# A change to a kernel

A Trainium2 kernel in raw Bass. Each change is traced through the code before it is run; then its result is given, and at the end why.

## The inputs

From the reference program:

~~~python
D_MODEL = 1024
BATCH = 1
SEQ = 1024
DEPTH = 1
DEC_BATCH = 8
DEC_SEQ = 8
PAST_LEN = 8192
PAGE_SIZE = 128
HEAD_DIM = 64
N_HEADS_A = D_MODEL // 128
WIDTH_A = N_HEADS_A * HEAD_DIM
WIDTH_B = D_MODEL - WIDTH_A
MIX_WIDTH = WIDTH_A + WIDTH_B
DILATED_BRANCHES = ((128, 1), (512, 4), (2048, 16))
WIN_MAX = 2048
CONV_WIDTH = 31
D_FF = 2816
N_MEM = 256
N_HEADS_X = 4
HEAD_DIM_X = D_MODEL // N_HEADS_X
EPS = 1e-6
kernel_name = 'hybrid_dilated_conformer_decoder_step'
_drawn_inputs = setup_inputs
def setup_inputs(seed: int = 0) -> dict:
    key = jax.random.key(seed)
    ks = iter(jax.random.split(key, 48))
    nrm = lambda shape, scale: jax.random.normal(next(ks), shape, jnp.float32) * scale
    gain = lambda shape: 1.0 + nrm(shape, 0.02)
    w_buf = min(WIN_MAX, PAST_LEN)
    L = DEPTH
    return {
        'x_prompt': nrm((BATCH, SEQ, D_MODEL), 1.0),
        'x_sample': nrm((DEC_BATCH, DEC_SEQ, D_MODEL), 1.0),
        'mem_prompt': nrm((BATCH, N_MEM, D_MODEL), 1.0),
        'cache_win_k': nrm((L, DEC_BATCH, w_buf, N_HEADS_A, HEAD_DIM), 1.0),
        'cache_win_v': nrm((L, DEC_BATCH, w_buf, N_HEADS_A, HEAD_DIM), 1.0),
        'cache_conv': nrm((L, DEC_BATCH, CONV_WIDTH - 1, WIDTH_B), 0.5),
        'cache_mem_k': nrm((L, DEC_BATCH, N_MEM, N_HEADS_X, HEAD_DIM_X), 1.0),
        'cache_mem_v': nrm((L, DEC_BATCH, N_MEM, N_HEADS_X, HEAD_DIM_X), 1.0),
        'ffn1_norm': gain((L, D_MODEL)),
        'ffn1_gate': nrm((L, D_MODEL, D_FF), D_MODEL ** -0.5),
        'ffn1_up': nrm((L, D_MODEL, D_FF), D_MODEL ** -0.5),
        'ffn1_down': nrm((L, D_FF, D_MODEL), D_FF ** -0.5),
        'mix_norm': gain((L, D_MODEL)),
        'w_in': nrm((L, D_MODEL, 3 * WIDTH_A + 2 * WIDTH_B), D_MODEL ** -0.5),
        'conv_w': nrm((L, CONV_WIDTH, WIDTH_B), CONV_WIDTH ** -0.5),
        'conv_b': nrm((L, WIDTH_B), 0.02),
        'conv_ln_g': gain((L, WIDTH_B)),
        'conv_ln_b': nrm((L, WIDTH_B), 0.02),
        'w_out': nrm((L, MIX_WIDTH, D_MODEL), MIX_WIDTH ** -0.5),
        'xattn_norm': gain((L, D_MODEL)),
        'mem_norm': gain((L, D_MODEL)),
        'w_cq': nrm((L, D_MODEL, N_HEADS_X * HEAD_DIM_X), D_MODEL ** -0.5),
        'w_ck': nrm((L, D_MODEL, N_HEADS_X * HEAD_DIM_X), D_MODEL ** -0.5),
        'w_cv': nrm((L, D_MODEL, N_HEADS_X * HEAD_DIM_X), D_MODEL ** -0.5),
        'w_co': nrm((L, N_HEADS_X * HEAD_DIM_X, D_MODEL), (N_HEADS_X * HEAD_DIM_X) ** -0.5),
        'ffn2_norm': gain((L, D_MODEL)),
        'ffn2_gate': nrm((L, D_MODEL, D_FF), D_MODEL ** -0.5),
        'ffn2_up': nrm((L, D_MODEL, D_FF), D_MODEL ** -0.5),
        'ffn2_down': nrm((L, D_FF, D_MODEL), D_FF ** -0.5),
        'final_norm': gain((D_MODEL,)),
    }
def setup_inputs(seed=0):
    import zlib
    import numpy as np
    out = dict(_drawn_inputs(seed))
    spreads = {}
    factors = {'ffn1_norm': 6.81,
     'mix_norm': 2.694,
     'conv_b': 3.682,
     'conv_ln_g': 50.52,
     'conv_ln_b': 59.304,
     'xattn_norm': 23.089,
     'mem_norm': 8.644,
     'ffn2_norm': 26.368,
     'final_norm': 25.104,
     'cache_win_k': 2.756,
     'cache_win_v': 3.339}
    for name, (base, spread) in spreads.items():
        noise = np.random.default_rng([zlib.crc32(name.encode()), seed]).standard_normal(out[name].shape)
        drawn = base * np.exp(spread * noise) if base else spread * noise
        out[name] = __import__('jax').numpy.asarray(drawn.astype(out[name].dtype))
    for name, factor in factors.items():
        out[name] = (out[name] * factor).astype(out[name].dtype)
    return out
~~~

## The kernel

This version passes the check below. Parts that the changes do not touch are left out, as marked.

~~~python
from collections import defaultdict
from contextlib import ExitStack
import concourse.bass as bass
import numpy as np
from concourse import mybir
F32 = mybir.dt.float32
F32R = mybir.dt.float32r
ALU = mybir.AluOpType
ACT = mybir.ActivationFunctionType
AX = mybir.AxisListType
P = 128
D = 1024
KT = D // P
SEQ, NB, TS = 1024, 8, 8
TSAMP = NB * TS
T = SEQ + TSAMP
CHUNKS = [(0, 384), (384, 384), (768, T - 768)]
NC = len(CHUNKS)
DFF = 2816
FG = DFF // (2 * P)
H, HD = 8, 64
WA = H * HD
CT = WA // P
CONVW = 31
# ... lines 25 to 33 left out
QT = SEQ // P
MT = NMEM // P
SLOTS = 4
# ... lines 37 to 42 left out
DIL = 4
# ... lines 44 to 46 left out
FAR = P // DIL
BW = FAR * (QT - 2) + 2 * P
# ... lines 49 to 77 left out
def decoder_layer(nc, I, O):
    ctx = ExitStack()
    def sem(name):
        return ctx.enter_context(nc.semaphore(name))
    def alloc(stack, name, shape, dt=F32):
        return stack.enter_context(nc.sbuf_tensor(name, shape, dt))
    z = nc.dram_tensor("z_scratch", (20 * P, T), F32).ap()
    zx = nc.dram_tensor("zx_scratch", (KT * P, T), F32).ap()
    mix = nc.dram_tensor("mix_scratch", (KT * P, T), F32).ap()
# ... lines 87 to 92 left out
    ident = alloc(ctx, "ident", [P, P])
    ones = alloc(ctx, "ones", [P, P])
    vecs = alloc(ctx, "vecs", [P, 61])
# ... lines 96 to 98 left out
    V_CB, V_LG, V_LB = 48, 52, 56
# ... lines 100 to 105 left out
    with ExitStack() as g:
# ... lines 107 to 149 left out
        with ExitStack() as f:
            Us = alloc(f, "Us", [P, CT, NB, PAD + TS])
            U = alloc(f, "U", [P, CT, T])
            ya = alloc(f, "ya", [P, CT, T])
            with ExitStack() as q:
                cc_in = alloc(q, "cc_in", [4 * PAD, 2, WA])
            stage3 = alloc(f, "stage3", [P, 2, T])
            with ExitStack() as q:
# ... lines 158 to 160 left out
            with ExitStack() as q:
                tapped = alloc(q, "tapped", [P, 2, CONVW, TSAMP])
            sq_ln = alloc(f, "sq_ln", [P, CT, T - 768])
# ... lines 164 to 166 left out
    with ExitStack() as g:
        ucs = alloc(g, "ucs", [4 * PAD, 3, WA])
    ahead = ExitStack()
    sbias = alloc(ahead, "sbias", [P, NKEY])
    Qall = alloc(ahead, "Qall", [P, CT, TSAMP])
    Kall = alloc(ahead, "Kall", [P, CT, TSAMP])
# ... lines 173 to 195 stand in the diff
        Kc = alloc(g, "Kc", [P, 6, 512])
        Kt = alloc(g, "Kt", [P, CT, SQ * TS])
        Ss = alloc(g, "Ss", [P, NKEY])
        halves = alloc(g, "halves", [P, H * TS])
        sstat = alloc(g, "sstat", [P, 8])
        mix0 = alloc(g, "mix0", [P, MIX0])
        Vw = alloc(g, "Vw", [P, 2, OB + RB, WA])
        oS = alloc(g, "oS", [P, CT, NB, TS])
        PTs = alloc(g, "PTs", [P, HB + 1, P])
        OV = alloc(g, "OV", [P, WA])
    ahead.close()
    with ExitStack() as g:
        xq.append(alloc(g, "xq1", [P, 2, SEQ]))
        xo = alloc(g, "xo", [P, 2, 2, SEQ])
# ... lines 210 to 215 left out
        cq = alloc(g, "cq", [P, KT, TSAMP])
        below = alloc(g, "below", [P, GAP + 2 * KT * T - 6 * SEQ - 4 * KT * NMEM - 6 * NMEM - 20 - KT * (4 * HX * TS + TSAMP)])
# ... lines 218 to 230 left out
    ps = ctx.enter_context(nc.psum_tensor("ps", [P, 8, 512], F32))
# ... lines 232 to 235 left out
    unit_done = sem("unit_done")
    met = sem("met")
    phase_end = sem("phase_end")
    OUT = O
# ... lines 240 to 243 left out
    UNIT = {}
# ... lines 245 to 248 left out
    COL = UNIT
# ... lines 250 to 268 left out
    S = {n: Sems(n) for n in ("st", "mk", "conv", "pa", "sa", "xa", "xs")}
# ... lines 270 to 284 left out
    shared, base = {}, defaultdict(int)
# ... lines 286 to 290 left out
        S[n] = Sems("g", shared, base)
# ... lines 292 to 305 left out
    win_s = {n: OUT[f"new_win_{n}_sample"].rearrange("o b t h e -> (o b t) (h e)") for n in "kv"}
# ... lines 307 to 310 left out
    WN, WP = len(wsteps), len(wsteps) // 2
# ... lines 312 to 388 left out
    def arrive(eng):
        eng.drain().then_inc(phase_end, 1)
    def barrier(eng, n):
        eng.drain().then_inc(phase_end, 1)
        eng.wait_ge(phase_end, 3 * n)
    @block.sync
    def _(sp):
        def load_unit(parity, split_needed, src, dst=None):
            sp.wait_ge(w_split, split_needed)
            sp.dma_start(raw[:, parity] if dst is None else dst, src).then_inc(raw_full[parity], 16)
        def ffn_loads(name, s):
# ... lines 400 to 417 left out
            def rest(i):
# ... lines 419 to 422 left out
                for w in range(2):
                    for q, need in ((2, 5), (3, 6), (0, 0), (1, 7)):
                        if need:
                            sp.wait_ge(s["lo"], i * NS + (lo + NP + 7 * w + need))
                        else:
                            sp.wait_ge(s["mix"], i * 8 + (mix_ + 4 * w + 4))
# ... lines 429 to 475 left out
        for name, c0, n in rows:
# ... lines 477 to 485 left out
        sp.dma_start(cc_in[:], cache_conv).then_inc(S["conv"]["cc_in"], 16)
        sp.wait_ge(N1["lo"], N1.base["lo"] + NP + NS * REST)
        in_loads()
        A, NM = S["pa"], S["nm"]
        def load_pair(i, p):
            for dst, r0 in ((qT, 0), (kTp, CT), (vT, 2 * CT)):
                sp.dma_start(dst[:, p], z[(2 * i + r0 + p) * P:(2 * i + r0 + p + 1) * P, 0:SEQ]
                             ).then_inc(A[f"in{p}"], 16)
# ... lines 494 to 508 stand in the diff
            for p in range(2):
                sp.wait_ge(A["s_full"], i * WN + WP * (p + 1))
                load_pair(i, p)
                sp.wait_ge(A["s_free"], i * (2 * WN) + 2 * WP * (p + 1))
                load_bias(i, p)
        first_loads("w_out")
        B = S["sa"]
        sp.wait_ge(S["conv"]["ucst"], 32)
        sp.dma_start(sbias[:], I["sample_bias"]).then_inc(B["bias"], 16)
        for dst, r0 in ((Qall, 0), (Kall, CT)):
            sp.dma_start(dst[:], z[r0 * P:(r0 + CT) * P, SEQ:T].rearrange("(k p) t -> p k t", p=P)
                         ).then_inc(B["qk_in"], 16)
        def load_rows(dst, n, b, done):
            c = win_c[n][bass.ds(b, 1), :, :].rearrange("b w e -> (b w) e")
            old = c[0:OLD, :].rearrange("(n g s r) e -> n g s (r e)", g=32, s=8, r=2)
            for n_ in range(OB // 2):
                sp.dma_start(dst[:, 2 * n_:2 * n_ + 2, :], old[n_, :, 0:4]).then_inc(done, 16)
            sp.dma_start(dst[:, OB:OB + RB, :], c[OLD:WBUF, :].rearrange("(p r) e -> p r e", r=RB)).then_inc(done, 16)
        def load_keys(b, slot):
            load_rows(Kw[slot], "k", b, B[f"k{slot}"])
        def load_values(b, slot, row):
            sp.wait_ge(B["v_used"], b + 1)
            load_rows(Vw[:, slot], "v", b, B[f"v{slot}"])
            sp.dma_start(Vn[:, slot], win_s["v"][bass.ds(row, TS), :]).then_inc(B[f"v{slot}"], 16)
        load_keys(0, 0)
        sp.wait_ge(phase_end, 3 * 5)
        sp.wait_ge(A["kst"], 32 * (H // 2) + 32)
        for p in range(2):
            sp.wait_ge(A[f"ost{p}"], 16 * (H // 4) + 16)
# ... lines 538 to 551 left out
        sp.wait_ge(B["o_free"], 1 + 2 * NB)
# ... lines 553 to 572 left out
        sp.wait_ge(phase_end, 3 * 8)
# ... lines 574 to 586 left out
        sp.dma_start(cq[:], zx[:, SEQ:T].rearrange("(k p) t -> p k t", p=P)).then_inc(Y["q_in"], 16)
# ... lines 588 to 623 left out
        for t in range(QT + 1):
            n = P if t < QT else TSAMP
            sp.wait_ge(F["tok"], F.base["tok"] + 2 * (t + 1))
            dst = yp[t * P:t * P + n, :] if t < QT else OUT["y_sample"].rearrange("b t d -> (b t) d")
            sp.dma_start(dst, ytok[0:n, t, :]).then_inc(F["out0"], 16)
        sp.wait_ge(F["out0"], F.base["out0"] + 16 * (QT + 1))
    @block.gpsimd
    def _(pool):
        pool.memset(ident[:], 0.0).then_inc(setup_done, 1)
# ... lines 633 to 646 left out
        def ffn_split(name, s):
# ... lines 648 to 652 left out
            for n in range(NP):
                q = n % 4 if n < 8 else (0, 2, 1, 3)[n - 8]
                pool.wait_ge(s[f"in{q}"], s.base[f"in{q}"] + 16 * (n // 4 + 1))
                if n < RING:
                    pool.wait_ge(unit_done, UNIT[name] + n // 2 + 1)
# ... lines 658 to 660 left out
            def rest(i):
# ... lines 662 to 675 left out
                def add(w, j, out, a, b, op):
                    pool.tensor_tensor(out, a, b, op).then_inc(s["mix"], 1)
                    pool.wait_ge(s["mix"], i * 8 + (mix_ + 4 * w + j + 1))
# ... lines 679 to 696 left out
                for n, q in enumerate((0, 2, 1, 3)):
# ... lines 698 to 701 left out
        def col_split(name, n, first=0, hi_here=True):
            u0, c0 = UNIT[name] + first, COL[name] + first
            with pool.Fori(0, n // 4) as i:
                for j in range(4):
# ... lines 706 to 711 left out
                    split(j % 2, i * 32 + 16 * ((u0 + j) // 2 + 1), i * 4 + (u0 + j), unit_hi(j), unit_lo(j),
                          unit_done, i * 4 + (c0 + j + 1), hi_here)
        def sort_classes():
            A = S["pa"]
            for i in range(H // 4):
                for p in range(2):
# ... lines 718 to 730 stand in the diff
        for name, n in plan:
            if name == "w_out":
                sort_classes()
# ... lines 734 to 738 left out
    def _(pe):
        pe.sem_inc(unit_done, SLOTS)
# ... lines 741 to 748 left out
        def norm(s, chunks, sqt):
            for c, (c0, n) in enumerate(chunks):
                for k in range(KT):
                    pe.wait_ge(s["sq"], s.base["sq"] + c * KT + k + 1)
                    pe.matmul(ps[:, 5 + c, 0:n], ones[:], sqt[:, k % 4, 0:n], start=(k == 0),
                              stop=(k == KT - 1)).then_inc(s["summed"], 1)
# ... lines 755 to 861 left out
        def proj(name, s, nunits, chunks, ah, al, h_need, beside_last=None):
            u0 = UNIT[name]
            nc_ = len(chunks)
            def four(i, beside=None):
                for w in range(4):
                    pe.wait_ge(w_split, i * 4 + (u0 + w + 3))
                    for c, (c0, n) in enumerate(chunks):
# ... lines 869 to 876 left out
                        mm.then_inc(s["part"] if c < nc_ - 1 else unit_done, 1)
# ... lines 878 to 886 left out
        def out_proj(name, s, sn):
            u0 = UNIT[name]
            def row_sum(c):
# ... lines 890 to 893 left out
                pe.matmul(ps[:, 5 + c, 0:n], ones[:], sq[:, j % 4, 0:n], start=False, stop=True
                          ).then_inc(sn["summed"], 1)
            for w in range(KT):
                pe.wait_ge(w_split, u0 + w + 3)
                for c, (c0, n) in enumerate(CHUNKS):
# ... lines 899 to 908 left out
                    mm.then_inc(s["part"] if c < NC - 1 else unit_done, 1)
            for c in range(1, NC):
                row_sum(c)
        def query_proj(s):
            u0 = UNIT["w_cq"]
            with pe.Fori(0, KT // 4) as i:
                for c, (c0, n) in enumerate(CHUNKS):
                    for w in range(4):
# ... lines 917 to 924 left out
                        mm.then_inc(s["part"] if c < NC - 1 else unit_done, 1)
        L, Z, C, M = S["load"], S["st"], S["conv"], S["mk"]
# ... lines 927 to 944 left out
        def spread(t):
            n, c = tile_rows(MT + t), t // 3
            pe.wait_ge(Z["diag"], t + 1)
            if t == 0:
                pe.wait_ge(L["vecs"], L.base["vecs"] + 2)
# ... lines 950 to 953 left out
        def kv_unit(u):
# ... lines 955 to 962 left out
            mm.then_inc(unit_done, 1)
        def kv_tokens(j):
# ... lines 965 to 967 left out
            for g_ in range(4):
# ... lines 969 to 974 left out
                mm.then_inc(M["tok_t"], 1)
# ... lines 976 to 1026 left out
        def ln_sums():
            N = S["ln"]
            for c, (c0, w) in enumerate(CHUNKS):
# ... lines 1030 to 1032 left out
                mm.then_inc(N["summed"], 1)
# ... lines 1034 to 1038 left out
        proj("w_in", S["nm"], 20, CHUNKS, hh, hl, lambda c, k: KT * c + k + 1, beside_projection)
        arrive(pe)
        pe.wait_ge(S["ln"]["var"], S["ln"].base["var"] + NC)
        for k in range(CT):
            pe.wait_ge(C["ug"], k + 1)
            pe.transpose(ps[0:PAD, 4 + k, 0:P], U[:, k, SEQ:SEQ + PAD], ident[:])
            for a in range(2):
                mm = pe.transpose(ps[0:120, 4 + k, (a + 1) * P:(a + 2) * P], cct[:, k, a, :], ident[:])
            mm.then_inc(C["ut"], 1)
# ... lines 1048 to 1059 stand in the diff
            def tbank():
                b = 4 + tf[0] % 2
                pe.wait_ge(A["t_free"], i * WT + (tf[0] + 1))
                tf[0] += 1
                return b
            def tokens(src, p, half):
                b = tbank()
                for k in range(4):
                    mm = pe.transpose(ps[:, b, k * P:(k + 1) * P], src[:, p, (4 * half + k) * P:(4 * half + k + 1) * P],
                                      ident[:])
                mm.then_inc(A["t_full"], 1)
            def scores(n):
                p, t = wsteps[n]
                if n % WP == 0:
                    pe.wait_ge(A[f"in{p}"], i * 64 + 64)
                    pe.wait_ge(A["sorted"], i * 6 + (3 * p + 1))
                if t == 2:
                    pe.wait_ge(A["sorted"], i * 6 + (3 * p + 2))
# ... lines 1078 to 1090 stand in the diff
            def turn(n, h):
                p, t = wsteps[n]
                pe.wait_ge(A["e"], i * (2 * WN) + (2 * n + h + 1))
                b = tbank()
                for k, (c, w) in reversed(list(enumerate(sum(blocks(t), [])))):
                    mm = pe.transpose(ps[0:w, b, k * P:(k + 1) * P], Sb[:, n % 2, h, c:c + w], ident[:])
                mm.then_inc(A["t_full"], 1)
# ... lines 1098 to 1105 stand in the diff
                for k in range(len(whole)):
                    for h in range(2):
                        mm = pe.matmul(ps[:, 6 + n % 2, 64 * h:64 * h + 64], PT[:, n % 2, h, len(cuts) + k, :],
                                       vtok[:, p, t + 1 - len(whole) + k, 64 * h:64 * h + 64], start=(k == 0 and h == 0),
                                       stop=(k == len(whole) - 1 and not cuts), skip_group_check=True)
                for k, (c, w) in enumerate(cuts):
                    for h in range(2):
                        for r in range(DIL):
                            mm = pe.matmul(ps[FAR * r:FAR * (r + 1), 6 + n % 2, 64 * h:64 * h + 64],
                                           PT[0:w, n % 2, h, k, FAR * r:FAR * (r + 1)],
# ... lines 1116 to 1121 stand in the diff
                pe.transpose(ps[:, 6 + n % 2, P:2 * P], O2[:, n % 2].rearrange("p h e -> p (h e)"), ident[:]
                             ).then_inc(A["o_full"], 1)
            scores(0)
            for half in range(2):
                tokens(vT, 0, half)
# ... lines 1127 to 1132 stand in the diff
                        if kind == "f":
                            pe.wait_ge(A["sorted"], i * 6 + (3 * p_ + 3))
                        tokens({"f": vc, "v": vT, "k": kTp}[kind], p_, half)
# ... lines 1136 to 1148 left out
        for i in range(NB // SQ):
# ... lines 1150 to 1162 left out
            def scores(q, k):
                if q % 2 == 0 and k == 0:
                    pe.wait_ge(B["q"], i * (2 * H + 1) + H * (q // 2 + 1) + 1)
# ... lines 1166 to 1204 left out
            def turn_output(q):
                pe.wait_ge(B["ov"], i * SQ + (q + 1))
                pe.wait_ge(B["o_free"], i * (2 * SQ) + (2 * q + 1))
# ... lines 1208 to 1238 left out
        for i in range(HX // 2):
# ... lines 1240 to 1254 left out
            def xvalues(n):
                p, t = xsteps[n]
                pe.wait_ge(X["t_free"], i * XN + (n + 3))
                pe.wait_ge(X["o_free"], i * XN + (n + 1))
# ... lines 1259 to 1356 left out
    def _(act):
        def norm(s, chunks, src, sqt, rst, tbt, hit, split=True):
            for what, c, m in norm_order(len(chunks)):
                c0, n = chunks[c]
                if what == "sq":
                    j = c * KT + m
                    if j >= 4:
                        act.wait_ge(s["summed"], s.base["summed"] + j - 3)
# ... lines 1365 to 1372 left out
        def ffn(s):
            pg, pp, ad, sg, prod, hhi = (s.base[n] for n in ("gate", "pp", "part", "sg", "prod", "hhi"))
            pp += 28
            def turned(q):
                act.wait_ge(s["summed"], s.base["summed"] + q + 1)
# ... lines 1378 to 1385 left out
            def silu(j):
# ... lines 1387 to 1389 left out
                act.activation(gated[:, f, c0:c0 + n], ps[:, j % 4, 0:n], ACT.Silu).then_inc(s["sg"], 1)
# ... lines 1391 to 1411 left out
            def halved(i):
                def keep(w, m, dst, bank):
                    for c in range(2):
                        act.wait_ge(s["pp"], i * 28 + (pp + 14 * w + 2 * m + c + 1))
                        act.copy(part(dst, *((0, 0), (1, 1), (1, 0))[m], c), ps[:, bank + c, 0:CW]).then_inc(s["up"], 1)
                def silu_sum(n, f, t):
                    for c in range(2):
                        act.wait_ge(s["part"], i * 12 + (ad + 2 * n + c + 1))
                        act.activation(part(gated, f, t, c), part(gated, f, t, c), ACT.Silu).then_inc(s["sg"], 1)
# ... lines 1421 to 1430 left out
                for c in range(2):
                    act.wait_ge(s["pp"], i * 28 + (pp + 12 + c + 1))
                    act.activation(part(gated, 0, 1, c), ps[:, c, 0:CW], ACT.Silu).then_inc(s["sg"], 1)
# ... lines 1434 to 1442 left out
        def store_proj(name, s, stg, nunits, first, dst):
            with act.Fori(0, nunits // 4) as i:
                for w in range(4):
                    act.wait_ge(s[f"st{w % 2}"], s.base[f"st{w % 2}"] + i * 32 + 16 * (w // 2 + 1))
                    for c, (c0, n) in enumerate(CHUNKS):
# ... lines 1448 to 1450 left out
                        else:
                            act.wait_ge(unit_done, i * 4 + (SLOTS + COL[name] + first + w + 1))
                        act.copy(stg[:, w % 2, c0:c0 + n], ps[:, j % 4, 0:n]).then_inc(s["free"], 1)
                    act.wait_ge(s["free"], s.base["free"] + i * 12 + (4 + NC * (first + w + 1)))
                    act.dma_start(dst[bass.ds(i * (4 * P) + w * P, P), :], stg[:, w % 2, :]
                                  ).then_inc(s[f"st{w % 2}"], 16)
            for w in range(2):
                act.wait_ge(s[f"st{w}"], s.base[f"st{w}"] + 8 * nunits + 16)
        def gate_units(s):
            C = S["conv"]
            with act.Fori(0, CT // 2) as i:
                for w in range(4):
                    k = bass.ds(i * 2 + w // 2, 1)
                    for c, (c0, n) in enumerate(CHUNKS):
# ... lines 1465 to 1467 left out
                        else:
                            act.wait_ge(unit_done, i * 4 + (SLOTS + COL["w_in"] + w + 1))
# ... lines 1470 to 1479 left out
        def tap_samples(k):
            C = S["conv"]
# ... lines 1482 to 1484 left out
            for t in range(CONVW):
                out = tapped[:, k % 2, t, :].rearrange("p (b t) -> p b t", t=TS)
                if t == 0:
                    act.activation(out, Us[:, k, :, t:t + TS], ACT.Identity, scale=taps[:, k, t:t + 1],
                                   bias=vecs[:, V_CB + k:V_CB + k + 1]).then_inc(C["tapped"], 1)
# ... lines 1490 to 1492 left out
        def ln_squares():
            C, N = S["conv"], S["ln"]
            for c, (c0, n) in enumerate(CHUNKS):
                for k in range(CT):
                    act.wait_ge(C["xc"], c * CT + k + 1)
                    act.activation(square_home(c)[:, k, 0:n], ya[:, k, c0:c0 + n], ACT.Square).then_inc(N["sq"], 1)
        def ln_roots():
            C, N = S["conv"], S["ln"]
# ... lines 1501 to 1516 stand in the diff
                act.wait_ge(s[f"st{w % 2}"], s.base[f"st{w % 2}"] + 16 * (u // 2 + 1))
                for c, (c0, n) in enumerate(CHUNKS):
                    if c < NC - 1:
                        act.wait_ge(s["part"], s.base["part"] + 2 * (2 * CT + u) + c + 1)
# ... lines 1521 to 1526 stand in the diff
                    tap_samples(k)
                if u == 3 * CT - 3:
                    ln_squares()
                if u == 3 * CT - 2:
                    ln_roots()
        def split_input(s):
            for c, (c0, n) in enumerate(CHUNKS):
                kn = KT // len(MIX[c])
                for k in range(KT):
                    if k % kn == 0:
                        act.wait_ge(s[MIX[c][k // kn]], s.base[MIX[c][k // kn]] + 16)
                    if s is S["sc"] and c == NC - 1 and k == 0:
# ... lines 1539 to 1541 left out
        def out_norm(s, sn, beside_last=None):
            def square(j):
# ... lines 1544 to 1548 left out
                dst = sums[:, c, 0:n] if w == 0 else sq[:, j % 4, 0:n]
                act.activation(dst, x[:, w, c0:c0 + n], ACT.Square).then_inc(sn["sq"], 1)
# ... lines 1551 to 1553 left out
            for what, c, k in tail_order():
# ... lines 1555 to 1557 left out
                elif what == "root":
                    act.wait_ge(sn["summed"], sn.base["summed"] + c + 1)
# ... lines 1560 to 1567 left out
        def copy_queries(i, c):
            s, (c0, n) = S["nx"], CHUNKS[c]
            for w in range(4):
# ... lines 1571 to 1574 left out
                else:
                    act.wait_ge(unit_done, i * 4 + SLOTS + COL["w_cq"] + w + 1)
# ... lines 1577 to 1586 left out
        for w in range(2):
            act.sem_inc(S["nm"][f"st{w}"], 16)
# ... lines 1589 to 1605 left out
        def kv_out(u):
            act.wait_ge(unit_done, SLOTS + u + 1)
# ... lines 1608 to 1611 left out
        def kv_tokens(j):
            if j == 1:
                act.wait_ge(M["kvst"], 16)
            for g_ in range(4):
                t, h = divmod(g_, 2)
                act.wait_ge(M["tok_t"], 4 * j + g_ + 1)
# ... lines 1618 to 1658 left out
        norm(S["nm"], CHUNKS, x, sq3, rs3, tb3, hh)
        gate_units(S["nm"])
        store_units(S["nm"])
        arrive(act)
        C = S["conv"]
# ... lines 1664 to 1667 left out
                     ).then_inc(C["ucs"], 1)
        act.wait_ge(C["ucs"], 2 * CT)
        act.dma_start(new_conv_p, ucs[0:PAD, 0, :]).then_inc(C["ucst"], 16)
# ... lines 1671 to 1682 stand in the diff
            tf = [0]
            def evac(dst):
                act.wait_ge(A["t_full"], i * WT + (tf[0] + 1))
                nb = dst.shape[1]
                act.copy(dst, ps[:, 4 + tf[0] % 2, 0:nb * P].rearrange("p (k c) -> p k c", c=P)
                         ).then_inc(A["t_free"], 1)
                tf[0] += 1
            def tokens(kind, p, half):
                if kind == "v" and half == 0:
                    act.wait_ge(A["kst"], i * 64 + (32 + 32 * p))
                dst = {"f": vfar[:, p], "v": vtok[:, p], "k": ktok}[kind]
                evac(dst[:, 4 * half:4 * half + 4, :])
                if half == 1 and kind != "f":
                    act.wait_ge(A["t_free"], i * WT + (tf[0] + 2))
                    act.dma_start(win_p[kind][:, :, bass.ds(i * (2 * P) + p * P, P)], dst[:]).then_inc(A["kst"], 16)
            def exp(n, h):
                p, t = wsteps[n]
                act.wait_ge(A["s_free"], i * (2 * WN) + (2 * WN + 2 * n + h + 1))
                w = far(t) + near(t)
                act.activation(Sb[:, n % 2, h, 0:w], Sb[:, n % 2, h, 0:w], ACT.Exp, bias=stat[:, n % 4, 0, h:h + 1],
                               scale=-1.0, accum_out=stat[:, n % 4, 1, h:h + 1]).then_inc(A["e"], 1)
# ... lines 1704 to 1716 stand in the diff
                        continue
                    if n >= 2 and h == 0 and c == 0:
                        act.wait_ge(A["v_full"], i * WN + (n - 1))
# ... lines 1720 to 1722 left out
                if n == WP + 2:
                    store(0)
            store(1)
        act.wait_ge(A["tokst"], 32)
# ... lines 1727 to 1770 left out
        for i in range(HX // 2):
# ... lines 1772 to 1775 left out
            def xstore(p):
                act.wait_ge(X["o_free"], i * XN + (2 + QT * (p + 1)))
# ... lines 1778 to 1838 left out
    def _(dve):
        def norm(s, chunks, src, sqt, rst, tbt, gain, hit, lot, split=True):
# ... lines 1841 to 1846 left out
            for what, c, m in norm_order(len(chunks)):
                c0, n = chunks[c]
                if what == "var":
                    dve.wait_ge(s["summed"], s.base["summed"] + KT * (c + 1))
# ... lines 1851 to 1868 left out
        def ffn(s, sn, beside_last=None):
# ... lines 1870 to 1884 left out
            def differences(k):
# ... lines 1886 to 1890 left out
                for c in range(2):
# ... lines 1892 to 1896 left out
                    dve.tensor_tensor(a[c], a[c], l12(c), ALU.subtract).then_inc(s["summed"], 1)
                for c in range(2):
# ... lines 1899 to 1903 left out
                    dve.tensor_tensor(b[c], b[c], l11(c), ALU.add).then_inc(s["summed"], 1)
                    low(6 * k + c, tl[:, 0, k, c * CW:(c + 1) * CW], a[c], th[:, 0, k, c * CW:(c + 1) * CW])
                for c in range(2):
# ... lines 1907 to 1910 left out
                    dve.tensor_tensor(a[c], a[c], l21(c), ALU.add).then_inc(s["summed"], 1)
# ... lines 1912 to 1914 left out
            def last_difference(n):
# ... lines 1916 to 1925 left out
                dve.tensor_tensor(out, out, l11, ALU.subtract).then_inc(s["summed"], 1)
# ... lines 1927 to 1978 left out
            def halved(i, beside=None):
                def summed(w, n, out, bank, kept):
# ... lines 1981 to 2026 left out
        def add_proj(name, s, sn, gain):
            split_input(s)
            arrive(dve)
            def add(j):
# ... lines 2031 to 2034 left out
                else:
                    dve.wait_ge(unit_done, SLOTS + COL[name] + w + 1)
# ... lines 2037 to 2081 left out
        dve.sem_inc(S["pa"]["o_free"], 2)
        for p in range(2):
            dve.sem_inc(S["pa"][f"ost{p}"], 16)
        L, Z, C, N1 = S["load"], S["st"], S["conv"], S["n1"]
# ... lines 2086 to 2134 left out
        for t in range(QT + 1):
# ... lines 2136 to 2140 left out
            if t == 5:
                dve.wait_ge(L["vecs_t"], L.base["vecs_t"] + 1)
                dve.tensor_copy(vecs[:, 0:60], ps[:, 7, 0:60]).then_inc(L["vecs"], 1)
                dve.tensor_copy(taps[:], ps[:, 7, 64:64 + CT * CONVW].rearrange("p (k t) -> p k t", t=CONVW)
                                ).then_inc(L["vecs"], 1)
        inverse(MT + QT)
        dve.wait_ge(L["vecs"], L.base["vecs"] + 2)
# ... lines 2148 to 2167 left out
        for what, k, t in conv_order():
            if what == "sum":
                sum_samples(k)
            elif what == "glu":
                dve.wait_ge(S["nm"]["free"], S["nm"].base["free"] + 4 + 2 * NC * (k + 1))
# ... lines 2173 to 2177 left out
            else:
                bank = 4 + 2 * (k % 2)
                acc = ps[:, bank:bank + 2, :].rearrange("p b c -> p (b c)")
                src, dst, w = U[:, k, t:t + SEQ], acc if t < CONVW - 1 else ya[:, k, 0:SEQ], taps[:, k, t:t + 1]
# ... lines 2182 to 2190 left out
        for c, (c0, n) in enumerate(CHUNKS):
# ... lines 2192 to 2194 left out
            dve.tensor_scalar(mu[:, c % 2, 0:n], ps[:, LNB[c], 0:n], 1.0 / WA, None, ALU.mult).then_inc(C["mu"], 1)
            dve.wait_ge(C["mu"], c + 1)
            for k in range(CT):
                dve.tensor_tensor(ya[:, k, c0:c0 + n], ya[:, k, c0:c0 + n], mu[:, c % 2, 0:n], ALU.subtract
# ... lines 2199 to 2203 left out
        for c, (c0, n) in enumerate(CHUNKS):
            dve.wait_ge(N["summed"], N.base["summed"] + c + 1)
            dve.tensor_scalar(mrs[:, c, 0:n], ps[:, LNB[c], 0:n], 1.0 / WA, EPS, ALU.mult, ALU.add
                              ).then_inc(N["var"], 1)
        for c, (c0, n) in enumerate(CHUNKS):
# ... lines 2209 to 2211 left out
            for k in range(CT):
                dve.scalar_tensor_tensor(out=ya[:, k, c0:c0 + n], in0=ya[:, k, c0:c0 + n],
                                         scalar=vecs[:, V_LG + k:V_LG + k + 1], in1=mrs[:, c, 0:n], op0=ALU.mult,
                                         op1=ALU.mult).then_inc(C["ln"], 1)
        arrive(dve)
        arrive(dve)
        dve.wait_ge(C["ut"], CT)
        A = S["pa"]
# ... lines 2220 to 2228 stand in the diff
                w = far(t) + near(t)
                if n % WP == 0 and h == 0:
                    dve.wait_ge(A[f"in{p}"], i * 64 + 64)
# ... lines 2232 to 2234 left out
                dve.tensor_tensor_reduce(out=Sb[:, n % 2, h, 0:w], in0=ps[:, 2 * h + n % 2, 0:w],
                                         in1=pb[:, p, h, BW - w:BW],
                                         scale=-0.125, scalar=3.0e38, op0=ALU.add, op1=ALU.min,
                                         accum_out=stat[:, n % 4, 0, h:h + 1]).then_inc(A["s_free"], 1)
            def normalise(n):
                dve.wait_ge(A["e"], i * (2 * WN) + (2 * n + 2))
                dve.reciprocal(stat[:, n % 4, 2, :], stat[:, n % 4, 1, :]).then_inc(A["r"], 1)
                dve.wait_ge(A["r"], i * WN + (n + 1))
                dve.wait_ge(A["v_full"], i * WN + (n + 1))
                dve.tensor_tensor(O2[:, n % 2], ps[:, 6 + n % 2, 0:P].rearrange("p (h e) -> p h e", e=HD),
                                  stat[:, n % 4, 2, :].unsqueeze(2).to_broadcast([P, 2, HD]), ALU.mult
                                  ).then_inc(A["scaled"], 1)
            def output(n):
# ... lines 2248 to 2253 stand in the diff
            for h in range(2):
                mask(0, h)
            for n in range(WN):
# ... lines 2257 to 2262 stand in the diff
                    normalise(n - 1)
            output(WN - 2)
            normalise(WN - 1)
            output(WN - 1)
        arrive(dve)
        B = S["sa"]
        dve.sem_inc(B["t_freed"], 1)
# ... lines 2270 to 2275 stand in the diff
            def queries(q):
                dve.wait_ge(B["s_full"], i * SQ + (q + 2))
                for h in range(H):
# ... lines 2279 to 2290 left out
            def swap(dst, src, need):
                for half in range(2):
                    dve.tensor_copy(sstat[64 * half:64 * half + 64, dst:dst + 1],
                                    sstat[64 - 64 * half:128 - 64 * half, src:src + 1]).then_inc(B["mx"], 1)
# ... lines 2295 to 2313 left out
            def output(q):
                dve.wait_ge(B["ot"], i * SQ + (q + 1))
                for hf in range(2):
                    rows_ = slice(64 * hf, 64 * hf + 64)
                    src = ps[rows_, 7, 0:CT * 80].rearrange("p (k c) -> p k c", c=80)[:, :, hf * TS:(hf + 1) * TS]
                    dve.tensor_copy(oS[rows_, :, bass.ds(i * SQ + q, 1), :].rearrange("p k o t -> p k (o t)"), src
                                    ).then_inc(B["o_free"], 1)
# ... lines 2321 to 2349 left out
        dve.sem_inc(X["o_free"], 2)
        for p in range(2):
            dve.sem_inc(X[f"ost{p}"], 16)
        for i in range(HX // 2):
# ... lines 2354 to 2365 left out
            def xout(n):
# ... lines 2367 to 2370 left out
                dve.tensor_copy(xo[:, p, :, t * P:(t + 1) * P], ps[:, 4 + n % 2, 0:2 * P]
                                .rearrange("p (k c) -> p k c", c=P)).then_inc(X["o_free"], 1)
# ... lines 2373 to 2400 left out
        for i in range(2):
# ... lines 2402 to 2423 left out
            for h in range(HX):
                src = ps[:, 6 + h // 2, (h % 2) * 2 * P:(h % 2 + 1) * 2 * P].rearrange("p (k b c) -> p k b c", k=2, b=4)
                dst = mixin[:, NC - 1, 2 * h:2 * h + 2, SEQ - 768 + 32 * i:SEQ - 768 + 32 * i + 32]
# ... lines 2427 to 2482 left out
~~~

## The check

Each version is built for the chip and then run in the instruction-level simulator with its race detector on. The run must end, and the outputs must be finite and agree with the reference within bounds. A version can fail by a data race, a semaphore race, a deadlock, NaN or inf, wrong values, a read of memory that it has not written, or a refusal by the build. The simulator fills memory that was never written with NaN and refuses most reads of bytes that still belong to an earlier tile.

## Change 1, to the kernel above

~~~diff
--- before.py
+++ after.py
@@ -173,23 +173,27 @@
     Kw = [alloc(ahead, "Kw0", [P, OB + RB, WA])]
     Qc = alloc(ahead, "Qc", [P, 2, CT, H * TS])
     with ExitStack() as g:
-        qT = alloc(g, "qT", [P, 2, SEQ])
-        kTp = alloc(g, "kTp", [P, 2, SEQ])
-        vT = alloc(g, "vT", [P, 2, SEQ])
-        pb = alloc(g, "pb", [P, 2, 2, BW])
-        ks = alloc(g, "ks", [P, 2, CT, TSAMP])
-        kvs = alloc(g, "kvs", [TSAMP, 2, WA])
-        qs = alloc(g, "qs", [P, 2, SEQ])
         Sb = alloc(g, "Sb", [P, 2, 2, BW])
         kc = alloc(g, "kc", [P, 2, SEQ])
         vc = alloc(g, "vc", [P, 2, SEQ])
         PT = alloc(g, "PT", [P, 2, 2, 4, P])
+        ktok = alloc(g, "ktok", [P, QT, P])
+        O2 = alloc(g, "O2", [P, 2, 2, HD])
+        stat = alloc(g, "stat", [P, 4, 3, 2])
+        alloc(g, "below_qs", [P, 480])
+        qs = alloc(g, "qs", [P, 2, SEQ])
+        alloc(g, "below_qkvb", [P, 192])
+        qkvb = alloc(g, "qkvb", [P, 2, CT, T])
+        qT, kTp, vT = (qkvb[:, :, j, 0:SEQ] for j in range(3))
+        pb = qkvb[:, :, 3, 0:2 * BW].rearrange("p a (h n) -> p a h n", h=2)
+        with ExitStack() as q:
+            alloc(q, "before_ks", [P, SEQ])
+            ks = alloc(q, "ks", [P, CT, 2, TSAMP])
+            kvs = alloc(q, "kvs", [P, WA])
+        oT = alloc(g, "oT", [P, 2, SEQ])
+        alloc(g, "stage3_end", [P, 128])
         vtok = alloc(g, "vtok", [P, 2, QT, P])
         vfar = alloc(g, "vfar", [P, 2, QT, P])
-        ktok = alloc(g, "ktok", [P, QT, P])
-        oT = alloc(g, "oT", [P, 2, SEQ])
-        stat = alloc(g, "stat", [P, 4, 3, 2])
-        O2 = alloc(g, "O2", [P, 2, 2, HD])
     with ExitStack() as g:
         Kw.append(alloc(g, "Kw1", [P, OB + RB, WA]))
         Vn = alloc(g, "Vn", [TS, 2, WA])
@@ -494,15 +498,16 @@
         def load_bias(i, p):
             sp.dma_start(pb[:, p], I["prompt_bias"][4 * i + 2 * p:4 * i + 2 * p + 2, :, :].rearrange("h p n -> p h n")
                          ).then_inc(A[f"in{p}"], 16)
-        sp.wait_ge(unit_done, SLOTS + COL["w_out"])
+        sp.wait_ge(S["ln"]["summed"], S["ln"].base["summed"] + NC)
         load_bias(0, 0)
         sp.wait_ge(NM["st0"], NM.base["st0"] + 16 + 16 * (CT + 1))
         load_pair(0, 0)
         for w in range(2):
             sp.wait_ge(NM[f"st{w}"], NM.base[f"st{w}"] + 16 + 8 * 3 * CT)
         for a in range(2):
-            sp.dma_start(ks[:, a], z[(1 + a) * CT * P:(2 + a) * CT * P, SEQ:T].rearrange("(k p) t -> p k t", p=P)
+            sp.dma_start(ks[:, :, a, :], z[(1 + a) * CT * P:(2 + a) * CT * P, SEQ:T].rearrange("(k p) t -> p k t", p=P)
                          ).then_inc(A["tok_in"], 16)
+        sp.wait_ge(S["conv"]["obst"], 16 * NC)
         load_pair(0, 1)
         load_bias(0, 1)
         for i in range(1, H // 4):
@@ -718,13 +723,11 @@
                     pool.wait_ge(A[f"in{p}"], i * 64 + 64)
                     pool.wait_ge(S["conv"]["ug"], CT)
                     pool.sem_inc(met, 1)
-                    pool.tensor_copy(qs[:, p].rearrange("c (t r j) -> c t r j", r=DIL, j=FAR),
+                    pool.tensor_copy(qs[:, 1 - p].rearrange("c (t r j) -> c t r j", r=DIL, j=FAR),
                                      qT[:, p].rearrange("c (t j r) -> c t r j", r=DIL, j=FAR)).then_inc(A["sorted"], 1)
                     for src, dst in ((kTp, kc), (vT, vc)):
                         if p == 0 and dst is kc:
-                            pool.wait_ge(phase_end, 3 * 4)
-                        if p == 0 and dst is vc:
-                            pool.wait_ge(S["conv"]["obst"], 16 * NC)
+                            pool.wait_ge(unit_done, SLOTS + COL["w_out"])
                             pool.sem_inc(met, 1)
                         pool.tensor_copy(dst[:, p].rearrange("c (r s) -> c r s", r=DIL),
                                          src[:, p].rearrange("c (s r) -> c r s", r=DIL)).then_inc(A["sorted"], 1)
@@ -1048,12 +1051,7 @@
         arrive(pe)
         A = S["pa"]
         pe.wait_ge(S["nm"]["free"], S["nm"].base["free"] + 4 + 20 * NC)
-        pe.wait_ge(A["tok_in"], 32)
         pe.wait_ge(C["ucs"], 2 * CT)
-        for a in range(2):
-            for k in range(CT):
-                mm = pe.transpose(ps[0:TSAMP, 6 + a, k * P:(k + 1) * P], ks[:, a, k, :], ident[:])
-            mm.then_inc(A["tok_t"], 1)
         for i in range(H // 4):
             tf = [0]
             upto = {}
@@ -1078,13 +1076,13 @@
                 pe.wait_ge(A["s_free"], i * (2 * WN) + (2 * WN + 2 * n - 2))
                 for h in range(2):
                     mm = pe.matmul(ps[:, 2 * h + n % 2, far(t):far(t) + near(t)],
-                                   qs[64 * h:64 * h + 64, p, t * P:(t + 1) * P],
+                                   qs[64 * h:64 * h + 64, 1 - p, t * P:(t + 1) * P],
                                    kTp[64 * h:64 * h + 64, p, (t + 1) * P - near(t):(t + 1) * P], start=True, stop=True)
                 if far(t):
                     for r in range(DIL):
                         for h in range(2):
                             mm = pe.matmul(ps[FAR * r:FAR * (r + 1), 2 * h + n % 2, 0:far(t)],
-                                           qs[64 * h:64 * h + 64, p, t * P + FAR * r:t * P + FAR * (r + 1)],
+                                           qs[64 * h:64 * h + 64, 1 - p, t * P + FAR * r:t * P + FAR * (r + 1)],
                                            kc[64 * h:64 * h + 64, p, r * (SEQ // DIL):r * (SEQ // DIL) + far(t)],
                                            start=True, stop=True)
                 mm.then_inc(A["s_full"], 1)
@@ -1098,8 +1096,8 @@
                 upto[n] = tf[0]
             def values(n):
                 p, t = wsteps[n]
-                if i == 0 and n == 0:
-                    pe.wait_ge(A["tok_e"], 2)
+                if i == 0 and n == 3:
+                    pe.wait_ge(A["tok_e"], 1)
                 pe.wait_ge(A["t_free"], i * WT + (upto[n] + 2))
                 pe.wait_ge(A["o_free"], i * WN + (n + 1))
                 cuts, whole = blocks(t)
@@ -1116,6 +1114,12 @@
                                            vfar[0:w, p, 2 * r + k, 64 * h:64 * h + 64], start=False,
                                            stop=(k == len(cuts) - 1), skip_group_check=True)
                 mm.then_inc(A["v_full"], 1)
+            def sample_tokens():
+                pe.wait_ge(A["tok_in"], 32)
+                pe.wait_ge(A["o_free"], 4)
+                for k in range(CT):
+                    mm = pe.transpose(ps[:, 7, k * P:(k + 1) * P], ks[:, k].rearrange("p a t -> p (a t)"), ident[:])
+                mm.then_inc(A["tok_t"], 1)
             def turn_output(n):
                 pe.wait_ge(A["scaled"], i * WN + (n + 1))
                 pe.sem_inc(met, 1)
@@ -1127,6 +1131,8 @@
             for n in range(WN):
                 if n + 1 < WN:
                     scores(n + 1)
+                if i == 0 and n == 4:
+                    sample_tokens()
                 for kind, p_, half in turns(n):
                     if kind != "p":
                         pe.wait_ge(A[f"in{p_}"], i * 64 + 64)
@@ -1501,16 +1507,16 @@
             for c, (c0, w) in enumerate(CHUNKS):
                 act.wait_ge(N["var"], N.base["var"] + c + 1)
                 act.activation(mrs[:, c, 0:w], mrs[:, c, 0:w], ACT.Sqrt).then_inc(N["std"], 1)
-        def ln_end():
+        def ln_end(c):
             C = S["conv"]
-            for c, (c0, n) in enumerate(CHUNKS):
-                for k in range(CT):
-                    act.wait_ge(C["ln"], CT * c + k + 1)
-                    act.activation(ya[:, k, c0:c0 + n], ya[:, k, c0:c0 + n], ACT.Silu,
-                                   bias=vecs[:, V_LB + k:V_LB + k + 1]).then_inc(C["ob"], 1)
-                act.wait_ge(C["ob"], CT * (c + 1))
-                act.dma_start(mix[CT * P:KT * P, c0:c0 + n].rearrange("(k p) t -> p k t", p=P), ya[:, :, c0:c0 + n]
-                              ).then_inc(C["obst"], 16)
+            c0, n = CHUNKS[c]
+            for k in range(CT):
+                act.wait_ge(C["ln"], CT * c + k + 1)
+                act.activation(ya[:, k, c0:c0 + n], ya[:, k, c0:c0 + n], ACT.Silu,
+                               bias=vecs[:, V_LB + k:V_LB + k + 1]).then_inc(C["ob"], 1)
+            act.wait_ge(C["ob"], CT * (c + 1))
+            act.dma_start(mix[CT * P:KT * P, c0:c0 + n].rearrange("(k p) t -> p k t", p=P), ya[:, :, c0:c0 + n]
+                          ).then_inc(C["obst"], 16)
         def store_units(s):
             for u in range(3 * CT):
                 w = u % 4
@@ -1521,6 +1527,8 @@
                     else:
                         act.wait_ge(unit_done, SLOTS + COL["w_in"] + 2 * CT + u + 1)
                     act.copy(stage3[:, w % 2, c0:c0 + n], ps[:, (w * NC + c) % 4, 0:n]).then_inc(s["free"], 1)
+                    if u == 3 * CT - 1 and c < NC - 1:
+                        ln_end(c)
                 act.wait_ge(s["free"], s.base["free"] + 4 + NC * (2 * CT + u + 1))
                 act.dma_start(z[u * P:(u + 1) * P, :], stage3[:, w % 2, :]).then_inc(s[f"st{w % 2}"], 16)
                 for k in {0: [0], 1: [1], 4: [2], 5: [3]}.get(u, []):
@@ -1671,12 +1679,7 @@
         act.dma_start(new_conv_s, ucs[:, 1:3, :]).then_inc(C["ucst"], 16)
         A = S["pa"]
         act.sem_inc(A["t_free"], 2)
-        ln_end()
-        act.wait_ge(A["tok_e"], 2)
-        act.dma_start(win_s["k"], kvs[:, 0, :]).then_inc(A["tokst"], 16)
-        act.dma_start(win_s["v"], kvs[:, 1, :]).then_inc(A["tokst"], 16)
-        for w in range(2):
-            act.wait_ge(S["nm"][f"st{w}"], S["nm"].base[f"st{w}"] + 8 * 3 * CT + 16)
+        ln_end(NC - 1)
         arrive(act)
         act.sem_inc(A["kst"], 32)
         for i in range(H // 4):
@@ -1704,13 +1707,19 @@
             def store(p):
                 act.wait_ge(A["o_free"], i * WN + (2 + WP * (p + 1)))
                 act.dma_start(mix[bass.ds(i * (2 * P) + p * P, P), 0:SEQ], oT[:, p]).then_inc(A[f"ost{p}"], 16)
+            for half in range(2):
+                tokens("v", 0, half)
             exp(0, 0)
             exp(0, 1)
-            act.wait_ge(C["obst"], 16 * NC)
-            for half in range(2):
-                tokens("v", 0, half)
+            if i == 0:
+                for w in range(2):
+                    act.wait_ge(S["nm"][f"st{w}"], S["nm"].base[f"st{w}"] + 8 * 3 * CT + 16)
             for n in range(WN):
                 p, t = wsteps[n]
+                if i == 0 and n == 6:
+                    act.wait_ge(A["tok_e"], 1)
+                    act.dma_start(win_s["k"], kvs[0:TSAMP, :]).then_inc(A["tokst"], 16)
+                    act.dma_start(win_s["v"], kvs[TSAMP:2 * TSAMP, :]).then_inc(A["tokst"], 16)
                 for kind, h, c in turns(n):
                     if kind != "p":
                         tokens(kind, h, c)
@@ -2220,9 +2229,6 @@
         dve.wait_ge(unit_done, SLOTS + COL["w_out"])
         dve.memset(Qc[:], 0.0).then_inc(S["sa"]["qz"], 1)
         dve.wait_ge(S["sa"]["qz"], 1)
-        for a in range(2):
-            dve.wait_ge(A["tok_t"], a + 1)
-            dve.tensor_copy(kvs[:, a, :], ps[0:TSAMP, 6 + a, :]).then_inc(A["tok_e"], 1)
         for i in range(H // 4):
             def mask(n, h):
                 p, t = wsteps[n]
@@ -2248,6 +2254,8 @@
                 p, t = wsteps[n]
                 if n % WP == 0:
                     dve.wait_ge(A[f"ost{p}"], i * 16 + 16)
+                if i == 0 and n == WP:
+                    dve.wait_ge(A["tokst"], 32)
                 dve.wait_ge(A["o_full"], i * WN + (n + 1))
                 dve.tensor_copy(oT[:, p, t * P:(t + 1) * P].rearrange("c (j r) -> c r j", r=DIL),
                                 ps[:, 6 + n % 2, P:2 * P].rearrange("c (r j) -> c r j", r=DIL)).then_inc(A["o_free"], 1)
@@ -2257,6 +2265,9 @@
                 if n + 1 < WN:
                     for h in range(2):
                         mask(n + 1, h)
+                if i == 0 and n == 4:
+                    dve.wait_ge(A["tok_t"], 1)
+                    dve.tensor_copy(kvs[:], ps[:, 7, :]).then_inc(A["tok_e"], 1)
                 if n >= 2:
                     output(n - 2)
                 if n >= 1:
@@ -2270,6 +2281,7 @@
         dve.sem_inc(B["o_free"], 1)
         dve.sem_inc(B["s_free"], 2)
         dve.tensor_tensor(halves[:], ident[:, 0:64], ident[:, 64:P], ALU.add).then_inc(B["qz"], 1)
+        dve.wait_ge(A["kst"], 32 * (H // 2) + 32)
         dve.wait_ge(B["bias"], 16)
         dve.wait_ge(B["qk_in"], 32)
         for i in range(NB // SQ):
~~~

### Trace

1. The diff in order.
   - Allocation: `Sb`, `kc`, `vc`, `PT`, `ktok`, `O2`, `stat` move low. `qT/kTp/vT/pb` become views of `qkvb`. `ks`/`kvs` share bytes with `oT`. Pads are added.
   - SP: the first bias load waits on `ln summed`, `ks` takes a new layout, and `obst` gates pair 1.
   - Pool: `qs` is indexed `1 - p`, and `kc` waits on `unit_done`.
   - PE: sample transposes become `sample_tokens()` in bank 7 at n=4, and `tok_e` is awaited in `values(3)`.
   - ACT: `ln_end` is split per chunk, `st` waits and sample stores move, and value tokens precede `exp`.
   - DVE: one `kvs` copy at n=4, a `tokst` wait at `output(WP)`, and a late `kst` wait.

2. Sizes in floats per partition, with BW = 32·6+256 = 448.
   - Sb 1792, kc 2048, vc 2048, PT 2048, ktok 1024, O2 256, stat 24, pad 480 put `qs` at 9720.
   - After qs 2048 and pad 192, `qkvb` starts at 11960 with 8704, which is the size of `U` (4352) plus `ya` (4352).
   - `oT` 2048 plus 128 is 2176, the size of `stage3`.
   - The sum is 26936 against 26904 before, so growth is 128 bytes.
   - The sizes imply `qkvb[:,0]` over `U`, `qkvb[:,1]` over `ya`, `oT` over `stage3`, and `qs[:,1]` over `Us` (1216 below `U`). The base lines are left out, so this is an inference.

3. Are the views in range? `pb` uses 896 of 1088 columns, reshaped to [2,448]. `qT` uses 1024 of 1088. Each view keeps the partition in dim 0. In range.

4. Does the early `load_bias(0, 0)` overwrite live `U`? It waits for all NC `ln summed`. Those sums need squares, which need `xc`, which follow the DVE convolution that reads `U`. PE still reads `U[:, k, SEQ:SEQ + PAD]` later, columns 1024..1053. The views write only 0:1024 and 0:896, so these are disjoint bytes. `load_pair(0, 0)` also needs five even stores, u=0,2,4,6,8, covering z rows 0, 4 and 8. Both sides close.

5. Is `ya` free when pair 1 lands? SP now has `sp.wait_ge(S["conv"]["obst"], 16 * NC)` = 48, all three chunk stores. `ln_end(0)` and `ln_end(1)` run in unit 11 after `ln_roots()` at u=10. `ln_end(NC - 1)` follows the conv-state stores. `C["ln"]` comes from DVE, which needs only roots already issued. No cycle appears, and ACT does not wait on SP's later loads.

6. Could Pool overwrite `Us` through `qs[:, 1]` at p=0? It waits `in0` = 64, whose bias DMA follows `ln summed`. That follows the DVE use of `tapped`, and hence ACT's reads of `Us`. At p=1, `qs[:, 0]` waits `in1`, which is behind `obst` 48 and so behind ACT's conv-state copies. Both score matmuls use `1 - p`, matching the writer.

7. Could `kc` or `vc` overwrite projection operands? Pool waits `unit_done` for every unit before `w_out`, so the projection has completed. The old wait also covered DVE and ACT arrivals. Whether `kc`'s new bytes held anything those engines still read is set by omitted lines. `pool.sem_inc(met, 1)` remains once per p=0 pass, now under `kc`.

8. Removed ACT `st` waits: can `oT` or `kvs` overwrite `stage3` while its stores read it? ACT waits both `st` counts before its first probability evacuation. `values(0)` needs that evacuation's `t_free`, DVE needs `v_full`, and `output(0)` follows. `ks` loads are behind SP's own `st` waits. Ordered.

9. `ks` sits at 1024..1535 and `kvs` at 1536..2047 of the `oT` space, all inside `oT[:, 1]`. `output(n)` for n ≥ WP=8 writes there. It waits `tokst` 32, and those stores follow `tok_e`, which follows `tok_t`. ACT issues them at n=6, before DVE needs them at loop n=10. The slot-0 half holds only the pad.

10. Bank 7, by count. `o_free` starts at 2; `output(0)` makes 3 and `output(1)` makes 4. `sample_tokens` waits 4, so every earlier odd-step read of bank 7 is finished. The next writer is `values(3)`, which waits `tok_e` 1. DVE's copy at n=4 comes after `mask(5)`, whose scores PE issues before `sample_tokens`.

11. Is there a deadlock? If `values(3)` ran at PE's n=3, it would wait for a transpose issued later. The call lines are left out. `upto[n]` is kept per step, which would be needless unless `values` runs after later turns. ACT's `v_full` wait of n-1 also fits `values(n-1)` at n. Then `turn_output(1)` at n=3 feeds `output(1)` on DVE's n=3, and the count 4 arrives. The printed evidence favours no cycle.

12. Shapes: `ks[:, k]` flattened is [128, 128] with a outer, so its transpose puts keys on rows 0..63 and values on 64..127. Four 128-column blocks fill `ps[:, 7, :]` = 512, one bank. `kvs[0:TSAMP]` and `kvs[TSAMP:2 * TSAMP]` go to k and v. The layout agrees.

13. Value tokens before `exp`: is WAR on `vtok` at i=1 lost? ACT waits `t_full`, incremented by PE transposes issued after the i=0 values. The Trainium skill's tensor engine page states that matmuls complete in program order, so the reads are over. At i=0 `vtok` lies above `stage3`, over the normalisation area. ACT has already waited for every `C["ln"]`.

14. `ktok` at 7936..8960 now meets the sample phase's `Kc`. DVE waits `kst` = 32·4+32 = 160: initial 32 plus 2·64, reachable. `halves` is written before that wait. With plausible sizes it falls inside `qs`, already consumed, but `NKEY` is not shown. The evacuation lines of `Kc` are also left out.

15. Weighing. No printed line yields a certain fault. The riskiest new access is the reuse of bank 7 with `kvs`, closed by `o_free` 4, `tok_e` 1 and `tokst` 32. The remaining doubt is overlay bytes in omitted allocations, where a race would be the way to fail. A pass is forecast.

Verdict before the run: it passes the check (chance of passing: 75 in 100).

### Result

The version passed the check. It also gave the right result on a Trainium2 chip.

## Why change 1 passed

A near version failed with a data race:

~~~text
RaceCondition: Single-core race (core 0)
WRITE(vtok) without proper synchronization with prior op READ(stage3) that updates g_st1 to 112, but this WRITE only waited on g_st1 >= 96. The prior op is SDMA packets on HWDGE queue of Activation (qActDynamicHW) engines 0,1,2,3,4,5,6,7,8,9,10,11,12,13,14,15 (#16 on engine 0).
Prior Instruction I-11672 : ACT DMACopy wait:S[g_free]>=64 out=[dt.float32@z_scratch_set+1531904:[[1088, 128], [1, 1088]]] in=[dt.float32@stage3_set+1088:[[2176, 128], [1, 1088]]] queue=qActDynamicHW mode=Copy oob_is_err=True cce_op=AluOpType.bypass single_packet=False ant_dge_precooked=True  update:S[g_st1]+=16
[cut]
~~~

From that version to this one:

~~~diff
--- before.py
+++ after.py
@@ -192,4 +192,5 @@
             kvs = alloc(q, "kvs", [P, WA])
         oT = alloc(g, "oT", [P, 2, SEQ])
+        alloc(g, "stage3_end", [P, 128])
         vtok = alloc(g, "vtok", [P, 2, QT, P])
         vfar = alloc(g, "vfar", [P, 2, QT, P])
@@ -2281,4 +2282,5 @@
         dve.sem_inc(B["s_free"], 2)
         dve.tensor_tensor(halves[:], ident[:, 0:64], ident[:, 64:P], ALU.add).then_inc(B["qz"], 1)
+        dve.wait_ge(A["kst"], 32 * (H // 2) + 32)
         dve.wait_ge(B["bias"], 16)
         dve.wait_ge(B["qk_in"], 32)
~~~

The easiest place to break was the ACT code that now runs `tokens("v", 0, half)` ahead of the moved waits `base[f"st{w}"] + 8 * 3 * CT + 16`. Its writes to `vtok` therefore precede the wait for st1 = 112.

The line that keeps this right is `alloc(g, "stage3_end", [P, 128])`. `stage3` has 2·1088 = 2176 floats per partition and `oT` has 2048. With the pad, `vtok` starts at 2176, past the end of `stage3`.

The near version lacks the pad, so the first 128 floats of `vtok[:, 0]` cover `stage3[:, 1]` columns 960..1087. The message's prior op reads `stage3_set+1088` and writes z at 1531904 = 1408·1088, which is row 11·128, the store of u=11. Its completion brings st1 to 112. ACT had only waited 96, from the slot wait `16 * (u // 2 + 1)` at u=11. The writer is likely the `evac` copy of half 0.

PE's `t_full` does not help: `load_pair(0, 0)` waits on st0 only.

The rule, from the message and the Trainium skill's DMA page, is that a DMA has finished reading its source for certain once its full semaphore count has arrived, and that a smaller count on that semaphore does not show it.

The added `kst` wait (160 = 32 + 8·16) has no message of its own. The near version lacks it too, but the printed message is about `vtok`, so what its absence alone does is not shown.

The trace in hindsight. The forecast was right. Steps 2 and 13 hold the deciding fact: "128 is 2176, the size of `stage3`" and "`vtok` lies above `stage3`". The trace did not connect this to the u=11 store still in flight. Step 8 tested the moved `st` waits only for `oT` and `kvs`, and step 15 ranked bank 7 first.

Step 7 (`kc`'s new bytes), step 11 (where `values` is called), "over the normalisation area" in step 13, and step 14 (`ktok` meeting `Kc`, `halves` inside `qs`) rested on left-out lines or sizes. The pass settles that no deadlock or detected race arises from them in the simulator. It does not confirm the guessed addresses.

To carry over. When a wait for an outgoing DMA is moved after new writes and buffers are overlaid, compare the end of the DMA's source with the start of every buffer written before that wait, pads included.
